# A change to a kernel

A Trainium2 kernel in Tile for eight cores. Each change is traced through the code before it is run; then its result is given, and at the end why.

## The inputs

From the reference program:

~~~python
D_MODEL = 1024
BATCH = 1
SEQ = 1024
DEPTH = 1
DEC_BATCH = 1
DEC_SEQ = 4096
PAST_LEN = 128
HEAD_DIM = 64
N_HEADS = 8
KV_HEADS = 2
GROUP = N_HEADS // KV_HEADS
D_ATTN = N_HEADS * HEAD_DIM
D_KV = KV_HEADS * HEAD_DIM
D_CONV = D_MODEL // 2
CONV_GROUPS = 8
D_MIX = D_ATTN + D_CONV
WINDOW = 128
BLOCK = 128
KEY_SPAN = BLOCK + 2 * WINDOW
CONV_K = 31
CONV_PAD = (CONV_K - 1) // 2
PROJ_WIDTH = D_ATTN + 2 * D_KV + D_ATTN + 2 * D_CONV + D_CONV
SPLITS = (D_ATTN, D_ATTN + D_KV, D_ATTN + 2 * D_KV, 2 * D_ATTN + 2 * D_KV,
          2 * D_ATTN + 2 * D_KV + 2 * D_CONV)
EPS = 1e-6
NEG = -1e30
kernel_name = "hymba_swa_conformer_encoder"
_drawn_inputs = setup_float32
def setup_float32(seed: int = 0) -> dict:
    key = jax.random.key(0)
    ks = jax.random.split(key, 12)
    f32 = jnp.float32
    x_prompt = jax.random.normal(ks[0], (BATCH, SEQ, D_MODEL), f32)
    x_sample = jax.random.normal(ks[1], (DEC_BATCH, DEC_SEQ, D_MODEL), f32)
    norm_g = 1.0 + 0.02 * jax.random.normal(ks[2], (DEPTH, D_MODEL), f32)
    w_in = jax.random.normal(ks[3], (DEPTH, D_MODEL, PROJ_WIDTH), f32) * D_MODEL ** -0.5
    attn_sink = 0.5 * jax.random.normal(ks[4], (DEPTH, N_HEADS), f32)
    dw_w = jax.random.normal(ks[5], (DEPTH, CONV_K, D_CONV), f32) * CONV_K ** -0.5
    dw_b = 0.02 * jax.random.normal(ks[6], (DEPTH, D_CONV), f32)
    conv_ln_g = 1.0 + 0.02 * jax.random.normal(ks[7], (DEPTH, D_CONV), f32)
    conv_ln_b = 0.02 * jax.random.normal(ks[8], (DEPTH, D_CONV), f32)
    w_out = jax.random.normal(ks[9], (DEPTH, D_MIX, D_MODEL), f32) * D_MIX ** -0.5
    final_g = 1.0 + 0.02 * jax.random.normal(ks[10], (D_MODEL,), f32)
    return {"x_prompt": x_prompt, "x_sample": x_sample, "norm_g": norm_g, "w_in": w_in,
            "attn_sink": attn_sink, "dw_w": dw_w, "dw_b": dw_b, "conv_ln_g": conv_ln_g,
            "conv_ln_b": conv_ln_b, "w_out": w_out, "final_g": final_g}
def setup_float32(seed=0):
    import zlib
    import numpy as np
    out = dict(_drawn_inputs(seed))
    spreads = {}
    factors = {'norm_g': 6.787,
     'attn_sink': 8.0,
     'dw_b': 18.662,
     'conv_ln_g': 34.932,
     'conv_ln_b': 35.617,
     'final_g': 8.497}
    for name, (base, spread) in spreads.items():
        noise = np.random.default_rng([zlib.crc32(name.encode()), seed]).standard_normal(out[name].shape)
        drawn = base * np.exp(spread * noise) if base else spread * noise
        out[name] = __import__('jax').numpy.asarray(drawn.astype(out[name].dtype))
    for name, factor in factors.items():
        out[name] = (out[name] * factor).astype(out[name].dtype)
    return out
def setup_inputs():
    return {k: jnp.asarray(v).astype(jnp.bfloat16) for k, v in setup_float32(0).items()}
~~~

## The kernel

This version passes the check below. Lines that stand in the diff are not repeated here, as marked.

~~~python
import numpy as np
from concourse import bass, mybir
BF = mybir.dt.bfloat16
F32 = mybir.dt.float32
ACT = mybir.ActivationFunctionType
ALU = mybir.AluOpType
D = 1024
NB = 5
T = NB * 128
EPS = 1e-6
SEG = (0, 544)
PADT = 704
GROUPS = [list(range(8))]
def input_shard_spec():
    ax = ("core_a", "core_b", "hbm")
    return {"x_prompt": (None, ax, None), "x_sample": (None, ax, None)}
def _tables():
    q = np.arange(128)[:, None]
    j = np.arange(384)[None, :]
    dist = np.abs(q - j + 128)
    far = np.where(dist <= 128, dist, 1e33).astype(np.float32)
    stack = (np.arange(128)[:, None] % 32 == np.arange(32)[None, :]).astype(np.float32)
    ident = np.eye(128, dtype=np.float32)
    edge = np.zeros((8, 2), np.float32)
    edge[0, 0] = -1e30
    edge[7, 1] = -1e30
    return ident, far, stack, edge
def kernel(tc, ins, outs):
    nc = tc.nc
    V, G, A, PE, SP = nc.vector, nc.gpsimd, nc.scalar, nc.tensor, nc.sync
    ident_np, far_np, stack_np, edge_np = _tables()
    ident_d = nc.inline_tensor(ident_np, "k_ident")
    far_d = nc.inline_tensor(far_np, "k_far")
    stack_d = nc.inline_tensor(stack_np, "k_stack")
    edge_d = nc.inline_tensor(edge_np, "k_edge")
    w_in = ins["w_in"][0]
    w_out_d = ins["w_out"][0]
# ... lines 38 to 95 stand in the diff
        V.tensor_scalar(hprm[:], prm[:], 0.5, None, ALU.mult)
        sink = a.tile([128, 8], F32, name="sink")
# ... lines 98 to 113 stand in the diff
            V.tensor_scalar(wst[32 * j:32 * j + 32, :, :], dwT[:, :, j::4], 0.5, None, ALU.mult)
# ... lines 115 to 190 stand in the diff
        G.tensor_copy(kv[:, :, 5, :], kvr6[:, bass.ds(pid + 2, 1), :, 2, :].squeeze(1))
        G.tensor_copy(kv[:, :, 8, :], kvr6[:, bass.ds(pid + 2, 1), :, 0, :].squeeze(1))
        her6 = her[:].rearrange("p s (b e t) -> p s b e t", b=4, e=4)
        G.tensor_copy(h2[:, :, 544:559], her6[:, bass.ds(pid, 1), :, 2, 0:15].squeeze(1))
# ... lines 195 to 245 stand in the diff
            den = wk.tile([128, 8], F32, name="den")
            V.tensor_tensor(den[:], es[:], sm[:], ALU.add)
            V.tensor_scalar(den[:], den[:], 0.5, None, ALU.mult)
# ... lines 249 to 336 stand in the diff
            if tb < 4:
                dst = outs[1][0].rearrange("(r b p) f -> b p r f", r=8, b=4)[tb]
# ... lines 339 to 341 stand in the diff
~~~

## The check

Each version is built for the chip and then run in the instruction-level simulator with its race detector on. The run must end, and the outputs must be finite and agree with the reference within bounds. A version can fail by a data race, a semaphore race, a deadlock, NaN or inf, wrong values, a read of memory that it has not written, or a refusal by the build. The simulator fills memory that was never written with NaN and refuses most reads of bytes that still belong to an earlier tile. Tile gives a tile its slot at its first write; tiles of one tag take their slots in the order in which the code first writes them, while other ready work may be reordered; a deadlock over slots is found when the kernel is built. The race detector takes semaphore waits and drains, with what follows from them, as order. Queue order serves between TensorE's matmuls and transposes, except in the row-tile case below; on another engine it does not order a compute instruction's write after an earlier compute instruction's read, whatever the distance. It also counts as data races, when nothing orders them, two engines on one PSUM bank and 32-partition quadrant, reads included; two matmuls from different row tiles of one tiling mode into one bank and quadrant; and two Pool instructions in which different Q7 cores both read or both write the same 16 partitions, the cores being counted from each operand's start partition. A wait on an engine's compute instruction covers its earlier compute instructions. Most reads of SBUF or PSUM bytes last written under another tensor's name are refused, padding included.

## Change 1, to the kernel above

~~~diff
--- before.py
+++ after.py
@@ -38,58 +38,109 @@
     pid = nc.partition_id()
     from contextlib import ExitStack
     with ExitStack() as top:
-        keep = top.enter_context(tc.sbuf_pool(name="keep", bufs=1))
-        x = keep.tile([128, NB, D], BF, name="x")
-        mixT = keep.tile([128, 8, T], BF, name="mixT")
-        w_out = keep.tile([128, 8, D], BF, name="w_out")
-        fg = keep.tile([128, D], BF, name="fg")
-        identf = keep.tile([128, 128], F32, name="identf")
-        ident = keep.tile([128, 128], BF, name="ident")
-        mhalf = keep.tile([128, 8], F32, name="mhalf")
+        a = top.enter_context(tc.sbuf_pool(name="a", bufs=1))
+        ov = top.enter_context(tc.sbuf_pool(name="ov", bufs=1))
+        wk = top.enter_context(tc.sbuf_pool(name="wk", bufs=2))
         psum = top.enter_context(tc.psum_pool(name="ps", bufs=2))
-        pA = ExitStack()
-        a = pA.enter_context(tc.sbuf_pool(name="a", bufs=1))
-        ov = pA.enter_context(tc.sbuf_pool(name="ov", bufs=1))
-        wk = pA.enter_context(tc.sbuf_pool(name="wk", bufs=2))
-        SP.dma_start(out=identf[:], in_=ident_d[:, :])
+        x = a.tile([128, NB, D], BF, name="x")
+        mixT = a.tile([128, 8, T], BF, name="mixT")
+        w_out = a.tile([128, 8, D], BF, name="w_out")
+        fg = a.tile([128, D], BF, name="fg")
+        ident = a.tile([128, 128], BF, name="ident")
+        mhalf = a.tile([128, 8], F32, name="mhalf")
+        gate = a.tile([128, 8, T], BF, name="gate")
+        hT = a.tile([128, 8, T], BF, name="hT")
+        qT = a.tile([128, 4, T], BF, name="qT")
+        kv = a.tile([128, 2, 9, 128], BF, name="kv")
+        h2 = a.tile([128, 4, PADT], BF, name="h2")
+        def over(shape, dt, name, offset):
+            return ov.tile(shape, dt, name=name, offset=offset)
+        identf = over([128, 128], F32, "identf", 73728)
+        kvr = over([128, 10, 768], BF, "kvr", 53248)
+        her = a.tile([128, 10, 256], BF, name="her")
+        A.dma_start(out=identf[:], in_=ident_d[:, :])
+        ng = a.tile([128, 8], BF, name="ng")
+        G.dma_start(out=ng[:], in_=ins["norm_g"][0].rearrange("(k p) -> p k", p=128))
         for tb in range(4):
             SP.dma_start(out=x[:, tb, :], in_=ins["x_sample"][0, tb * 128:(tb + 1) * 128, :])
         SP.dma_start(out=x[:, 4, :], in_=ins["x_prompt"][0])
-        cols = {"kv": (512, 256), "u": (1280, 1024), "q": (0, 512), "ga": (768, 512), "gc": (2304, 512)}
         w = {}
-        for name in ("kv", "u", "q", "gc", "ga"):
-            c0, n = cols[name]
-            off = {"u": 0, "kv": 16384, "q": 20480}.get(name)
-            w[name] = (a.tile([128, 8, n], BF, name="w_" + name) if off is None
-                       else ov.tile([128, 8, n], BF, name="w_" + name, offset=off))
-        ng = a.tile([128, 8], BF, name="ng")
-        G.dma_start(out=ng[:], in_=ins["norm_g"][0].rearrange("(k p) -> p k", p=128))
-        for name in ("kv", "u", "q", "gc", "ga"):
-            c0, n = cols[name]
-            for h in range(0, n, 512):
-                m = min(512, n - h)
-                SP.dma_start(out=w[name][:, :, h:h + m],
-                             in_=w_in[:, c0 + h:c0 + h + m].rearrange("(k p) n -> p k n", p=128))
-        far = a.tile([128, 384], F32, name="far")
-        G.dma_start(out=far[:], in_=far_d[:, :])
-        stackf = a.tile([128, 32], F32, name="stackf")
-        G.dma_start(out=stackf[:], in_=stack_d[:, :])
-        edge = a.tile([128, 2], F32, name="edge")
-        G.dma_start(out=edge[:], in_=edge_d[bass.ds(pid, 1), :].broadcast_to([128, 2]))
-        dw = a.tile([32, 512], BF, name="dw")
-        G.memset(dw[:], 0.0)
+        offs = {"kv": (512, 256, 16384), "u": (1280, 1024, 0), "ga": (768, 512, 36864), "q": (0, 512, 20480),
+                "gc": (2304, 512, 45056)}
+        for name, (c0, n, off) in offs.items():
+            w[name] = over([128, 8, n], BF, "w_" + name, off)
+        pieces = [("kv", 0, 256), ("u", 512, 512), ("u", 0, 512), ("ga", 0, 512), ("q", 0, 512), ("gc", 0, 512)]
+        for name, h, m in pieces:
+            c0 = offs[name][0]
+            SP.dma_start(out=w[name][:, :, h:h + m],
+                         in_=w_in[:, c0 + h:c0 + h + m].rearrange("(k p) n -> p k n", p=128))
+        SP.dma_start(out=w_out[:], in_=w_out_d.rearrange("(k p) n -> p k n", p=128))
+        V.memset(mhalf[:], -0.5)
+        for s in (0, 9):
+            V.memset(kvr[:, s, :], 0.0)
+            V.memset(her[:, s, :], 0.0)
+        dw = over([32, 512], BF, "dw", 71680)
+        V.memset(dw[:], 0.0)
+        V.memset(h2[:, :, 542:544], 0.0)
+        V.memset(h2[:, :, 702:704], 0.0)
+        he = a.tile([128, 4, 4, 16], BF, name="he")
+        V.memset(he[:], 0.0)
+        onesm = a.tile([128, 128], BF, name="onesm")
+        V.memset(onesm[:], 1.0 / 512)
+        ones1 = a.tile([128, 128], BF, name="ones1")
+        V.memset(ones1[:], 1.0)
+        V.tensor_copy(ident[:], identf[:])
+        ngf = a.tile([128, 8], F32, name="ngf")
+        V.tensor_copy(ngf[:], ng[:])
+        ss = a.tile([128, NB], F32, name="ss")
+        rr = a.tile([128, NB], F32, name="rr")
+        kp = psum.tile([128, 512], F32, name="kp", tag="s", bufs=3)
+        vp = psum.tile([128, 512], F32, name="vp", tag="s", bufs=3)
+        kvp = psum.tile([128, 2, 128], F32, name="kvp", tag="s", bufs=3)
+        for tb in range(NB):
+            junk = wk.tile([128, D], BF, name="junk", tag="t1")
+            A.activation(junk[:], x[:, tb, :], ACT.Square, scale=1.0 / 32, accum_out=ss[:, tb:tb + 1])
+            V.tensor_scalar(ss[:, tb:tb + 1], ss[:, tb:tb + 1], EPS, None, ALU.add)
+            G.tensor_tensor(rr[:, tb:tb + 1], ss[:, tb:tb + 1], mhalf[:, 0:1], ALU.pow)
+            xn = wk.tile([128, D], BF, name="xn", tag="t2")
+            V.tensor_scalar(xn[:], x[:, tb, :], rr[:, tb:tb + 1], None, ALU.mult)
+            tp = psum.tile([128, 8, 128], BF, name="tp", tag="t")
+            for k in range(8):
+                PE.transpose(tp[:, k, :], xn[:, k * 128:(k + 1) * 128], ident[:])
+            tok = slice(tb * 128, (tb + 1) * 128)
+            V.tensor_tensor(hT[:, :, tok], tp[:], ngf[:].unsqueeze(2).broadcast_to([128, 8, 128]), ALU.mult)
+            ko = kp[:, tok] if tb < 4 else kvp[:, 0, :]
+            vo = vp[:, tok] if tb < 4 else kvp[:, 1, :]
+            for k in range(8):
+                PE.matmul(ko, w["kv"][:, k, 0:128], hT[:, k, tok], start=k == 0, stop=k == 7)
+            for k in range(8):
+                PE.matmul(vo, hT[:, k, tok], w["kv"][:, k, 128:256], start=k == 0, stop=k == 7)
+        A.copy(kv[:, 0, 1:5, :].rearrange("p b t -> p (b t)"), kp[:])
+        A.copy(kv[:, 1, 1:5, :].rearrange("p b t -> p (b t)"), vp[:])
+        A.copy(kv[:, :, 7, :], kvp[:])
+        kve = a.tile([128, 2, 3, 128], BF, name="kve")
+        for e, s in enumerate((7, 4, 1)):
+            V.tensor_copy(kve[:, :, e, :], kv[:, :, s, :])
+        with tc.collective(replica_groups=GROUPS, shared_outs=[kvr[:]], sems=1) as cc:
+            inc = cc.remote_dma_broadcast_einops(kvr[:, 1:9, :], kve[:].rearrange("p a b c -> p (a b c)"),
+                                                 remote_sem=cc.sems[0], repeat="R p f -> S p R f")
+            cc.wait_inc(cc.sems[0], inc, acquire=[kvr[:]])
         G.dma_start(out=dw[0:31, :], in_=ins["dw_w"][0])
         prm = a.tile([128, 3, 4], BF, name="prm")
         for i, nm in enumerate(("dw_b", "conv_ln_g", "conv_ln_b")):
             G.dma_start(out=prm[:, i, :], in_=ins[nm][0].rearrange("(b p) -> p b", p=128))
         sinkb = a.tile([128, 8], BF, name="sinkb")
         G.dma_start(out=sinkb[:], in_=ins["attn_sink"][0:1, :].broadcast_to([128, 8]))
+        stackf = a.tile([128, 32], F32, name="stackf")
+        G.dma_start(out=stackf[:], in_=stack_d[:, :])
+        far = over([128, 384], F32, "far", 68608)
+        G.dma_start(out=far[:], in_=far_d[:, :])
+        edge = a.tile([128, 2], F32, name="edge")
+        G.dma_start(out=edge[:], in_=edge_d[bass.ds(pid, 1), :].broadcast_to([128, 2]))
         G.dma_start(out=fg[:], in_=ins["final_g"][None, :].broadcast_to([128, D]))
-        SP.dma_start(out=w_out[:], in_=w_out_d.rearrange("(k p) n -> p k n", p=128))
-        V.tensor_copy(ident[:], identf[:])
-        G.memset(mhalf[:], -0.5)
-        ngf = a.tile([128, 8], F32, name="ngf")
-        V.tensor_copy(ngf[:], ng[:])
+        wq2 = over([128, 8, 4, 2, 64], BF, "wq2", 28672)
+        for g in range(2):
+            G.tensor_copy(wq2[:, :, :, g, :], w["q"][:, :, g * 256:(g + 1) * 256].rearrange("p k (i n) -> p k i n", i=4))
         prmf = a.tile([128, 3, 4], F32, name="prmf")
         V.tensor_copy(prmf[:], prm[:])
         hprm = a.tile([128, 3, 4], F32, name="hprm")
@@ -98,16 +149,9 @@
         V.tensor_copy(sink[:], sinkb[:])
         nsink = a.tile([128, 8], F32, name="nsink")
         V.tensor_scalar(nsink[:], sinkb[:], -1.0, None, ALU.mult)
-        onesm = a.tile([128, 128], BF, name="onesm")
-        G.memset(onesm[:], 1.0 / 512)
-        ones1 = a.tile([128, 128], BF, name="ones1")
-        G.memset(ones1[:], 1.0)
-        bias = a.tile([128, 8, 384], BF, name="bias")
-        for h in range(8):
-            G.tensor_scalar(bias[:, h, :], far[:], -(2.0 ** -(h + 1)), 0.0, ALU.mult, ALU.add)
         stack = a.tile([128, 32], BF, name="stack")
         V.tensor_copy(stack[:], stackf[:])
-        dwT = a.tile([32, 16, 32], BF, name="dwT")
+        dwT = over([32, 16, 32], BF, "dwT", 72704)
         V.transpose(dwT[:].rearrange("p a b -> p (a b)"), dw[:])
         wst = a.tile([128, 16, 8], BF, name="wst")
         for j in range(4):
@@ -115,76 +159,73 @@
         wc = a.tile([128, 128, 32], BF, name="wc")
         G.tensor_tensor(wc[:], stack[:].unsqueeze(1).broadcast_to([128, 128, 32]),
                         wst[:].rearrange("p a k -> p (a k)").unsqueeze(2).broadcast_to([128, 128, 32]), ALU.mult)
-        hT = a.tile([128, 8, T], BF, name="hT")
-        ss = a.tile([128, NB], F32, name="ss")
-        ms = a.tile([128, NB], F32, name="ms")
-        rr = a.tile([128, NB], F32, name="rr")
-        for tb in range(NB):
-            junk = wk.tile([128, D], BF, name="junk", tag="t1")
-            A.activation(junk[:], x[:, tb, :], ACT.Square, accum_out=ss[:, tb:tb + 1])
-            V.tensor_scalar(ms[:, tb:tb + 1], ss[:, tb:tb + 1], 1.0 / D, EPS, ALU.mult, ALU.add)
-            G.tensor_tensor(rr[:, tb:tb + 1], ms[:, tb:tb + 1], mhalf[:, 0:1], ALU.pow)
-            xn = wk.tile([128, D], BF, name="xn", tag="t2")
-            V.tensor_scalar(xn[:], x[:, tb, :], rr[:, tb:tb + 1], None, ALU.mult)
-            tp = psum.tile([128, 8, 128], BF, name="tp", tag="s")
-            for k in range(8):
-                PE.transpose(tp[:, k, :], xn[:, k * 128:(k + 1) * 128], ident[:])
-            V.tensor_tensor(hT[:, :, tb * 128:(tb + 1) * 128], tp[:],
-                            ngf[:].unsqueeze(2).broadcast_to([128, 8, 128]), ALU.mult)
-        wq2 = ov.tile([128, 8, 4, 2, 64], BF, name="wq2", offset=28672)
-        for g in range(2):
-            G.tensor_copy(wq2[:, :, :, g, :], w["q"][:, :, g * 256:(g + 1) * 256].rearrange("p k (i n) -> p k i n", i=4))
-        def proj(wt, c0):
-            ps = psum.tile([128, T], F32, name="mm", tag="mm")
+        bias = [a.tile([128, 8, 384], BF, name="bias%d" % v) for v in range(4)]
+        def build_bias(v):
+            fv = far
+            if v:
+                fv = over([128, 384], F32, "farv%d" % v, 70144)
+                G.tensor_copy(fv[:], far[:])
+                if v & 1:
+                    G.tensor_scalar(fv[:, 0:128], far[:, 0:128], edge[:, 0:1], 0.0, ALU.add, ALU.add)
+                if v & 2:
+                    G.tensor_scalar(fv[:, 256:384], far[:, 256:384], edge[:, 1:2], 0.0, ALU.add, ALU.add)
+            for h in range(8):
+                G.tensor_scalar(bias[v][:, h, :], fv[:], -(2.0 ** -(h + 1)), 0.0, ALU.mult, ALU.add)
+        build_bias(0)
+        def banks(tags):
+            while True:
+                yield from tags
+        def proj(wt, c0, big, small, wait=None):
             for k in range(8):
                 lhsT = wt[:, k, c0:c0 + 128]
-                PE.matmul(ps[:, 0:512], lhsT, hT[:, k, 0:512], start=k == 0, stop=k == 7)
-                PE.matmul(ps[:, 512:640], lhsT, hT[:, k, 512:640], start=k == 0, stop=k == 7)
-            return ps
-        kv = a.tile([128, 2, 9, 128], BF, name="kv")
-        ps = proj(w["kv"], 0)
-        A.copy(kv[:, 0, 1:5, :], ps[:, 0:512].rearrange("p (b t) -> p b t", b=4))
-        A.copy(kv[:, 0, 7, :], ps[:, 512:640])
-        ps = psum.tile([128, T], F32, name="mm", tag="mm")
-        for tb in range(NB):
-            for k in range(8):
-                PE.matmul(ps[:, tb * 128:(tb + 1) * 128], hT[:, k, tb * 128:(tb + 1) * 128], w["kv"][:, k, 128:256],
-                          start=k == 0, stop=k == 7)
-        A.copy(kv[:, 1, 1:5, :], ps[:, 0:512].rearrange("p (b t) -> p b t", b=4))
-        A.copy(kv[:, 1, 7, :], ps[:, 512:640])
-        kve = a.tile([128, 2, 3, 128], BF, name="kve")
-        for e, s in enumerate((7, 4, 1)):
-            G.tensor_copy(kve[:, :, e, :], kv[:, :, s, :])
-        kvr = a.tile([128, 10, 768], BF, name="kvr")
-        her = a.tile([128, 10, 256], BF, name="her")
-        for s in (0, 9):
-            G.memset(kvr[:, s, :], 0.0)
-            G.memset(her[:, s, :], 0.0)
-        with tc.collective(replica_groups=GROUPS, shared_outs=[kvr[:]], sems=1) as cc:
-            inc = cc.remote_dma_broadcast_einops(kvr[:, 1:9, :], kve[:].rearrange("p a b c -> p (a b c)"),
-                                                 remote_sem=cc.sems[0], repeat="R p f -> S p R f")
-            cc.wait_inc(cc.sems[0], inc, acquire=[kvr[:]])
-        h2 = a.tile([128, 4, PADT], BF, name="h2")
-        G.memset(h2[:], 0.0)
-        he = a.tile([128, 4, 4, 16], BF, name="he")
-        G.memset(he[:], 0.0)
+                PE.matmul(big, lhsT, hT[:, k, 0:512], start=k == 0, stop=k == 7)
+                PE.matmul(small, lhsT, hT[:, k, 512:640], start=k == 0, stop=k == 7)
+                yield
+        BUFS = {"m": 2, "p": 1, "s": 3, "t": 2}
+        def bank(tag):
+            return psum.tile([128, 512], F32, name="bk_" + tag, tag=tag, bufs=BUFS[tag])
+        def gates(nm, tags):
+            pp = bank(next(tags) if nm == "ga" else "p")
+            o = 0 if nm == "ga" else 4
+            for i in range(4):
+                pb = bank(next(tags))
+                yield from proj(w[nm], i * 128, pb[:], pp[:, i * 128:(i + 1) * 128])
+                tg = wk.tile([128, 512], BF, name="tg")
+                A.activation(tg[:], pb[:], ACT.Tanh, scale=0.5)
+                V.scalar_tensor_tensor(gate[:, o + i, 0:512], tg[:], 1.0, pb[:], ALU.add, ALU.mult)
+            tg = wk.tile([128, 512], BF, name="tg")
+            A.activation(tg[:], pp[:], ACT.Tanh, scale=0.5)
+            V.scalar_tensor_tensor(gate[:, o:o + 4, 512:640], tg[:].rearrange("p (i t) -> p i t", i=4), 1.0,
+                                   pp[:].rearrange("p (i t) -> p i t", i=4), ALU.add, ALU.mult)
+        def drain(gen):
+            for _ in gen:
+                pass
+        tags = banks(("m", "t", "s"))
+        gpp, vpp = bank("p"), bank("m")
         for b in range(4):
-            gp = proj(w["u"], 512 + b * 128)
-            tg = wk.tile([128, T], BF, name="tg")
-            A.activation(tg[:], gp[:], ACT.Tanh, scale=0.5)
-            vp = proj(w["u"], b * 128)
-            V.scalar_tensor_tensor(h2[:, b, 15:527], tg[:, 0:512], 1.0, vp[:, 0:512], ALU.add, ALU.mult)
-            V.scalar_tensor_tensor(h2[:, b, 559:687], tg[:, 512:640], 1.0, vp[:, 512:640], ALU.add, ALU.mult)
+            gb, vb = bank("t"), bank("s")
+            drain(proj(w["u"], 512 + b * 128, gb[:], gpp[:, b * 128:(b + 1) * 128]))
+            tg = wk.tile([128, 512], BF, name="tg")
+            A.activation(tg[:], gb[:], ACT.Tanh, scale=0.5)
+            drain(proj(w["u"], b * 128, vb[:], vpp[:, b * 128:(b + 1) * 128]))
+            V.scalar_tensor_tensor(h2[:, b, 15:527], tg[:], 1.0, vb[:], ALU.add, ALU.mult)
+        tg = wk.tile([128, 512], BF, name="tg")
+        A.activation(tg[:], gpp[:], ACT.Tanh, scale=0.5)
+        V.scalar_tensor_tensor(h2[:, :, 559:687], tg[:].rearrange("p (i t) -> p i t", i=4), 1.0,
+                               vpp[:].rearrange("p (i t) -> p i t", i=4), ALU.add, ALU.mult)
         for e, o in enumerate((559, 15, 687 - 15, 527 - 15)):
-            G.tensor_copy(he[:, :, e, 0:15], h2[:, :, o:o + 15])
+            V.tensor_copy(he[:, :, e, 0:15], h2[:, :, o:o + 15])
         with tc.collective(replica_groups=GROUPS, shared_outs=[her[:]], sems=1) as cc:
             inc = cc.remote_dma_broadcast_einops(her[:, 1:9, :], he[:].rearrange("p a b c -> p (a b c)"),
                                                  remote_sem=cc.sems[0], repeat="R p f -> S p R f")
             cc.wait_inc(cc.sems[0], inc, acquire=[her[:]])
-        qT = a.tile([128, 4, T], BF, name="qT")
+        drain(gates("ga", tags))
+        qp = bank("p")
         for i in range(4):
-            ps = proj(wq2[:].rearrange("p k i g n -> p k (i g n)"), i * 128)
-            A.mul(qT[:, i, :], ps[:], 0.125)
+            qb = bank(next(tags))
+            drain(proj(wq2[:].rearrange("p k i g n -> p k (i g n)"), i * 128, qb[:], qp[:, i * 128:(i + 1) * 128]))
+            A.mul(qT[:, i, 0:512], qb[:], 0.125)
+        A.mul(qT[:, :, 512:640], qp[:].rearrange("p (i t) -> p i t", i=4), 0.125)
         kvr6 = kvr[:].rearrange("p s (a e t) -> p s a e t", a=2, e=3)
         G.tensor_copy(kv[:, :, 0, :], kvr6[:, bass.ds(pid, 1), :, 1, :].squeeze(1))
         G.tensor_copy(kv[:, :, 6, :], kvr6[:, bass.ds(pid, 1), :, 0, :].squeeze(1))
@@ -195,51 +236,59 @@
         G.tensor_copy(h2[:, :, 0:15], her6[:, bass.ds(pid, 1), :, 3, 0:15].squeeze(1))
         G.tensor_copy(h2[:, :, 687:702], her6[:, bass.ds(pid + 2, 1), :, 0, 0:15].squeeze(1))
         G.tensor_copy(h2[:, :, 527:542], her6[:, bass.ds(pid + 2, 1), :, 1, 0:15].squeeze(1))
-        gate = a.tile([128, 8, T], BF, name="gate")
-        def gates(nm, i):
-            ps = proj(w[nm], i * 128)
-            tg = wk.tile([128, T], BF, name="tg")
-            A.activation(tg[:], ps[:], ACT.Tanh, scale=0.5)
-            V.scalar_tensor_tensor(gate[:, (0 if nm == "ga" else 4) + i, :], tg[:], 1.0, ps[:], ALU.add, ALU.mult)
-        def attention(tb):
-            if tb in (0, 3, 4):
-                bt = wk.tile([128, 8, 384], BF, name="bt")
-                G.tensor_copy(bt[:], bias[:])
-                if tb in (0, 4):
-                    G.tensor_scalar(bt[:, :, 0:128], bias[:, :, 0:128], edge[:, 0:1], 0.0, ALU.add, ALU.add)
-                if tb in (3, 4):
-                    G.tensor_scalar(bt[:, :, 256:384], bias[:, :, 256:384], edge[:, 1:2], 0.0, ALU.add, ALU.add)
-            else:
-                bt = bias
+        st = over([128, 4, 4, PADT], BF, "st", 0)
+        for q in range(4):
+            for j in range(4):
+                SP.dma_start(out=st[32 * j:32 * j + 32, :, q, 0:PADT - 3],
+                              in_=h2[32 * q:32 * q + 32, :, j:j + PADT - 3])
+        for v in (1, 2, 3):
+            build_bias(v)
+        bias_of = (bias[1], bias[0], bias[0], bias[2], bias[3])
+        def attention(tb, fill):
+            bt = bias_of[tb]
             s0 = tb if tb < 4 else 6
+            tok = slice(tb * 128, (tb + 1) * 128)
             nm_ = wk.tile([128, 8], F32, name="nm_")
             sm = wk.tile([128, 8], F32, name="sm")
-            pv = psum.tile([128, 8, 64], F32, name="pv", tag="pv", bufs=1)
-            for i in range(4):
-                ptp = psum.tile([128, 2, 3, 128], BF, name="ptp", tag="pt", bufs=1)
-                sps = []
+            av = wk.tile([128, 8, 64], F32, name="av")
+            def scores(i):
+                ps = []
                 for g in range(2):
-                    sp_ = psum.tile([128, 384], F32, name="sp_", tag="s")
-                    PE.matmul(sp_[:], qT[64 * g:64 * g + 64, i, tb * 128:(tb + 1) * 128],
+                    sp_ = psum.tile([128, 384], F32, name="sp_", tag="s", bufs=3)
+                    PE.matmul(sp_[:], qT[64 * g:64 * g + 64, i, tok],
                               kv[64 * g:64 * g + 64, 0, s0:s0 + 3, :].rearrange("p a t -> p (a t)"),
                               start=True, stop=True)
-                    sps.append(sp_)
+                    ps.append(sp_)
+                out = []
                 for g in range(2):
                     h = 4 * g + i
-                    sp_ = sps[g]
-                    V.tensor_tensor_reduce(sp_[:], sp_[:], bt[:, h, :], -1.0, nsink[:, h:h + 1],
+                    V.tensor_tensor_reduce(ps[g][:], ps[g][:], bt[:, h, :], -1.0, nsink[:, h:h + 1],
                                            ALU.add, ALU.min, nm_[:, h:h + 1])
-                    p = wk.tile([128, 384], BF, name="p", bufs=4)
-                    A.activation(p[:], sp_[:], ACT.Exp, bias=nm_[:, h:h + 1], scale=-1.0, accum_out=sm[:, h:h + 1])
+                    p = wk.tile([128, 384], BF, name="p", bufs=6)
+                    A.activation(p[:], ps[g][:], ACT.Exp, bias=nm_[:, h:h + 1], scale=-1.0, accum_out=sm[:, h:h + 1])
+                    out.append(p)
+                return out
+            nxt = scores(0)
+            yield fill
+            for i in range(4):
+                cur = nxt
+                if i < 3:
+                    nxt = scores(i + 1)
+                yield fill
+                ptv = psum.tile([128, 512], F32, name="ptv", tag="t", bufs=2)
+                pt = ptv[:].bitcast(BF)
+                for g in range(2):
                     for kb in range(3):
-                        PE.transpose(ptp[:, g, kb, :], p[:, kb * 128:(kb + 1) * 128], ident[:])
+                        c = (g * 3 + kb) * 128
+                        PE.transpose(pt[:, c:c + 128], cur[g][:, kb * 128:(kb + 1) * 128], ident[:])
                 pts = wk.tile([128, 2, 3, 128], BF, name="pts")
-                V.tensor_copy(pts[:], ptp[:])
+                (V.tensor_copy if i % 2 else A.copy)(pts[:].rearrange("p g k t -> p (g k t)"), pt[:, 0:768])
+                yield fill
                 for g in range(2):
-                    h = 4 * g + i
                     for kb in range(3):
-                        PE.matmul(pv[:, h, :], pts[:, g, kb, :], kv[:, 1, s0 + kb, 64 * g:64 * g + 64],
-                                  start=kb == 0, stop=kb == 2)
+                        PE.matmul(ptv[:, 384 + 64 * g:448 + 64 * g], pts[:, g, kb, :],
+                                  kv[:, 1, s0 + kb, 64 * g:64 * g + 64], start=kb == 0, stop=kb == 2)
+                A.copy(av[:, i::4, :], ptv[:, 384:512].rearrange("p (g d) -> p g d", g=2))
             es = wk.tile([128, 8], F32, name="es")
             V.tensor_tensor(es[:], nm_[:], sink[:], ALU.add)
             A.activation(es[:], es[:], ACT.Exp)
@@ -249,88 +298,94 @@
             rd = wk.tile([128, 8], F32, name="rd")
             V.reciprocal(rd[:], den[:])
             ao = wk.tile([128, 8, 64], BF, name="ao")
-            V.tensor_tensor(ao[:], pv[:], rd[:].unsqueeze(2).broadcast_to([128, 8, 64]), ALU.mult)
-            aoT = psum.tile([128, 4, 128], BF, name="aoT", tag="pt", bufs=1)
+            G.tensor_tensor(ao[:], av[:], rd[:].unsqueeze(2).broadcast_to([128, 8, 64]), ALU.mult)
+            yield 2 * fill
+            aoT = psum.tile([128, 4, 128], BF, name="aoT", tag="t", bufs=2)
             for i in range(4):
                 PE.transpose(aoT[:, i, :], ao[:].rearrange("p h d -> p (h d)")[:, i * 128:(i + 1) * 128], ident[:])
-            V.tensor_tensor(mixT[:, 0:4, tb * 128:(tb + 1) * 128], aoT[:],
-                            gate[:, 0:4, tb * 128:(tb + 1) * 128], ALU.mult)
-        for i in range(4):
-            gates("ga", i)
-        attention(1)
-        attention(2)
-        sts = [ov.tile([128, 4, PADT], BF, name="st%d" % b, offset=5632 * b) for b in range(4)]
-        for b in range(4):
-            for j in range(4):
-                for q in range(4):
-                    SP.dma_start(out=sts[b][32 * j:32 * j + 32, q, 0:PADT - 3],
-                                 in_=h2[32 * q:32 * q + 32, b, j:j + PADT - 3])
-        hc = a.tile([128, 4, T], BF, name="hc")
-        for b in range(4):
-            ps = psum.tile([128, T], F32, name="mm", tag="mm")
-            for k in range(8):
-                for q in range(4):
-                    PE.matmul(ps[32 * q:32 * q + 32, 0:512], wc[:, (4 * b + q) * 8 + k, :],
-                              sts[b][:, q, 4 * k:4 * k + 512], start=k == 0, stop=k == 7, tile_position=(0, 32 * q))
-                for q in range(4):
-                    PE.matmul(ps[32 * q:32 * q + 32, 512:640], wc[:, (4 * b + q) * 8 + k, :],
-                              sts[b][:, q, 544 + 4 * k:544 + 4 * k + 128], start=k == 0, stop=k == 7,
-                              tile_position=(0, 32 * q))
-            A.activation(hc[:, b, :], ps[:], ACT.Identity, bias=prmf[:, 0, b:b + 1])
-        for i in range(4):
-            gates("gc", i)
-        mean = psum.tile([128, T], F32, name="mm", tag="mm")
-        for b in range(4):
-            PE.matmul(mean[:, 0:512], onesm[:], hc[:, b, 0:512], start=b == 0, stop=b == 3)
-            PE.matmul(mean[:, 512:640], onesm[:], hc[:, b, 512:640], start=b == 0, stop=b == 3)
-        sq = ov.tile([128, 4, T], BF, name="sq", offset=28672)
-        for b in range(4):
-            V.tensor_tensor(hc[:, b, :], hc[:, b, :], mean[:], ALU.subtract)
-            G.tensor_tensor(sq[:, b, :], hc[:, b, :], hc[:, b, :], ALU.mult)
-        var = psum.tile([128, NB], F32, name="var", tag="mm")
-        for tb in range(NB):
+            V.tensor_tensor(mixT[:, 0:4, tok], aoT[:], gate[:, 0:4, tok], ALU.mult)
+        hc = over([128, 4, T], BF, "hc", 68608)
+        def conv():
+            pp = bank("p")
             for b in range(4):
-                PE.matmul(var[:, tb:tb + 1], sq[:, b, tb * 128:(tb + 1) * 128], onesm[:, 0:1], start=b == 0, stop=b == 3)
-        ve = a.tile([128, NB], F32, name="ve")
-        V.tensor_scalar(ve[:], var[:], EPS, None, ALU.add)
-        rs = a.tile([128, NB], F32, name="rs")
-        G.tensor_tensor(rs[:], ve[:], mhalf[:, 0:NB], ALU.pow)
-        rb = psum.tile([128, T], F32, name="mm", tag="mm")
-        for tb in range(NB):
-            dg = wk.tile([128, 128], BF, name="dg")
-            V.tensor_scalar(dg[:], ident[:], rs[:, tb:tb + 1], None, ALU.mult)
-            PE.matmul(rb[:, tb * 128:(tb + 1) * 128], ones1[:], dg[:], start=True, stop=True)
+                pb = bank("m")
+                for k in range(8):
+                    for q in range(4):
+                        PE.matmul(pb[32 * q:32 * q + 32, :], wc[:, (4 * b + q) * 8 + k, :],
+                                  st[:, b, q, 4 * k:4 * k + 512], start=k == 0, stop=k == 7, tile_position=(0, 32 * q))
+                    for q in range(4):
+                        PE.matmul(pp[32 * q:32 * q + 32, b * 128:(b + 1) * 128], wc[:, (4 * b + q) * 8 + k, :],
+                                  st[:, b, q, 544 + 4 * k:544 + 4 * k + 128], start=k == 0, stop=k == 7,
+                                  tile_position=(0, 32 * q))
+                    if k % 2:
+                        yield
+                A.activation(hc[:, b, 0:512], pb[:], ACT.Identity, bias=prmf[:, 0, b:b + 1])
+                A.activation(hc[:, b, 512:640], pp[:, b * 128:(b + 1) * 128], ACT.Identity, bias=prmf[:, 0, b:b + 1])
         rbs = a.tile([128, T], BF, name="rbs")
-        A.copy(rbs[:], rb[:])
-        for b in range(4):
-            z0 = wk.tile([128, T], BF, name="z0", tag="t1")
-            V.tensor_tensor(z0[:], hc[:, b, :], rbs[:], ALU.mult)
-            tz = wk.tile([128, T], BF, name="tz", tag="t2")
-            A.activation(tz[:], z0[:], ACT.Tanh, scale=hprm[:, 1, b:b + 1], bias=hprm[:, 2, b:b + 1])
-            V.tensor_scalar(z0[:], z0[:], prmf[:, 1, b:b + 1], prmf[:, 2, b:b + 1], ALU.mult, ALU.add)
-            V.tensor_tensor(z0[:], z0[:], gate[:, 4 + b, :], ALU.mult)
-            V.scalar_tensor_tensor(mixT[:, 4 + b, :], tz[:], 1.0, z0[:], ALU.add, ALU.mult)
-        attention(0)
-        attention(3)
-        attention(4)
-        pA.close()
-        bp = top.enter_context(tc.sbuf_pool(name="b", bufs=2))
-        for tb in range(NB):
-            every = bp.tile([128, 8, D], BF, name="every", bufs=5)
-            ps = psum.tile([128, D], F32, name="mm", tag="mm")
-            for k in range(8):
-                for n in range(2):
-                    PE.matmul(ps[:, n * 512:(n + 1) * 512], mixT[:, k, tb * 128:(tb + 1) * 128],
-                              w_out[:, k, n * 512:(n + 1) * 512], start=k == 0, stop=k == 7)
-            y = bp.tile([128, D], F32, name="y")
-            V.scalar_tensor_tensor(y[:], ps[:], 0.25, x[:, tb, :], ALU.mult, ALU.add)
-            junk2 = bp.tile([128, D], BF, name="junk2")
-            s2 = bp.tile([128, 3], F32, name="s2")
-            A.activation(junk2[:], y[:], ACT.Square, accum_out=s2[:, 0:1])
-            V.tensor_scalar(s2[:, 1:2], s2[:, 0:1], 1.0 / D, EPS, ALU.mult, ALU.add)
-            G.tensor_tensor(s2[:, 2:3], s2[:, 1:2], mhalf[:, 0:1], ALU.pow)
-            o = bp.tile([128, D], BF, name="o")
-            V.scalar_tensor_tensor(o[:], y[:], s2[:, 2:3], fg[:], ALU.mult, ALU.mult)
+        def conv_norm():
+            mb, mp = bank("m"), bank("p")
+            for b in range(4):
+                PE.matmul(mb[:], onesm[:], hc[:, b, 0:512], start=b == 0, stop=b == 3)
+                PE.matmul(mp[:, 0:128], onesm[:], hc[:, b, 512:640], start=b == 0, stop=b == 3)
+            yield
+            V.tensor_tensor(hc[:, :, 512:640], hc[:, :, 512:640], mp[:, 0:128].unsqueeze(1).broadcast_to([128, 4, 128]),
+                            ALU.subtract)
+            sq = over([128, 4, T], BF, "sq", 28672)
+            for b in range(4):
+                V.tensor_tensor(hc[:, b, 0:512], hc[:, b, 0:512], mb[:], ALU.subtract)
+                (A.activation(sq[:, b, :], hc[:, b, :], ACT.Square) if b % 2 == 0 else
+                 G.tensor_tensor(sq[:, b, :], hc[:, b, :], hc[:, b, :], ALU.mult))
+                for _ in range(4):
+                    yield
+            var = bank("p")
+            for tb in range(NB):
+                for b in range(4):
+                    PE.matmul(var[:, tb:tb + 1], sq[:, b, tb * 128:(tb + 1) * 128], onesm[:, 0:1],
+                              start=b == 0, stop=b == 3)
+            ve = a.tile([128, NB], F32, name="ve")
+            V.tensor_scalar(ve[:], var[:, 0:NB], EPS, None, ALU.add)
+            rs = a.tile([128, NB], F32, name="rs")
+            G.tensor_tensor(rs[:], ve[:], mhalf[:, 0:NB], ALU.pow)
+            for _ in range(6):
+                yield
+            rb, rp = bank("m"), bank("p")
+            for tb in range(NB):
+                dg = wk.tile([128, 128], BF, name="dg")
+                V.tensor_scalar(dg[:], ident[:], rs[:, tb:tb + 1], None, ALU.mult)
+                PE.matmul(rb[:, tb * 128:(tb + 1) * 128] if tb < 4 else rp[:, 0:128], ones1[:], dg[:], start=True, stop=True)
+            A.copy(rbs[:, 0:512], rb[:])
+            A.copy(rbs[:, 512:640], rp[:, 0:128])
+        def conv_out():
+            for b in range(4):
+                z0 = wk.tile([128, T], BF, name="z0", tag="t1")
+                V.tensor_tensor(z0[:], hc[:, b, :], rbs[:], ALU.mult)
+                tz = wk.tile([128, T], BF, name="tz", tag="t2")
+                A.activation(tz[:], z0[:], ACT.Tanh, scale=hprm[:, 1, b:b + 1], bias=hprm[:, 2, b:b + 1])
+                V.tensor_scalar(z0[:], z0[:], prmf[:, 1, b:b + 1], prmf[:, 2, b:b + 1], ALU.mult, ALU.add)
+                V.tensor_tensor(z0[:], z0[:], gate[:, 4 + b, :], ALU.mult)
+                V.scalar_tensor_tensor(mixT[:, 4 + b, :], tz[:], 1.0, z0[:], ALU.add, ALU.mult)
+        ev = {1: (36864, "e0"), 2: (0, "e1"), 0: (16384, "e2"), 3: (36864, "e3"), 4: (0, "e4")}
+        cnt = [0]
+        def output(tb):
+            n_ = cnt[0] % 2
+            cnt[0] += 1
+            every = over([128, 8, D], BF, ev[tb][1], ev[tb][0])
+            y = over([128, D], F32, "y%d" % tb, 53248 + 4096 * n_)
+            o = over([128, D], BF, "o%d" % tb, 61440 + 2048 * n_)
+            s2 = wk.tile([128, 4], F32, name="s2")
+            for n in range(2):
+                ps = bank("m")
+                for k in range(8):
+                    PE.matmul(ps[:], mixT[:, k, tb * 128:(tb + 1) * 128], w_out[:, k, n * 512:(n + 1) * 512],
+                              start=k == 0, stop=k == 7)
+                    yield
+                half = slice(n * 512, (n + 1) * 512)
+                V.scalar_tensor_tensor(y[:, half], ps[:], 0.25, x[:, tb, half], ALU.mult, ALU.add)
+                junk = wk.tile([128, 512], BF, name="junk2")
+                A.activation(junk[:], y[:, half], ACT.Square, scale=1.0 / 32, accum_out=s2[:, n:n + 1])
+            V.tensor_scalar(s2[:, 2:3], s2[:, 0:1], s2[:, 1:2], EPS, ALU.add, ALU.add)
+            G.tensor_tensor(s2[:, 3:4], s2[:, 2:3], mhalf[:, 0:1], ALU.pow)
+            V.scalar_tensor_tensor(o[:], y[:], s2[:, 3:4], fg[:], ALU.mult, ALU.mult)
             with tc.collective(replica_groups=GROUPS, shared_outs=[every[:]], sems=1) as cc:
                 inc = cc.remote_dma_broadcast_einops(every[:], o[:], remote_sem=cc.sems[0], repeat="R p f -> S p R f")
                 cc.wait_inc(cc.sems[0], inc, acquire=[every[:]])
@@ -339,3 +394,36 @@
             else:
                 dst = outs[0][0].rearrange("(r p) f -> p r f", r=8)
             SP.dma_start(out=dst, in_=every[:])
+        def mix(main, filler):
+            for n in main:
+                for _ in range(n):
+                    next(filler, None)
+        def both(g1, g2):
+            live = [g1, g2]
+            while live:
+                for g in list(live):
+                    if next(g, live) is live:
+                        live.remove(g)
+                    else:
+                        yield 1
+        def seq(*gens):
+            for g in gens:
+                for _ in g:
+                    yield 1
+        f = seq(conv())
+        mix(attention(1, 1), f)
+        drain(f)
+        f = both(conv_norm(), gates("gc", banks(("m",))))
+        mix(attention(2, 2), f)
+        drain(f)
+        conv_out()
+        f = seq(output(1), output(2))
+        mix(attention(0, 2), f)
+        drain(f)
+        f = seq(output(0))
+        mix(attention(3, 1), f)
+        drain(f)
+        f = seq(output(3))
+        mix(attention(4, 1), f)
+        drain(f)
+        drain(output(4))
~~~

### Trace

1. The hunks in order.
 - Pools: `keep` and pool `b` go. One `a`, one `ov` and one `wk` live to the end. `ov` holds overlays by byte offset.
 - The norm and k/v projection are fused per token block. PSUM tags become `s` (3), `t` (2), `m` (2) and `p` (1).
 - Collectives: `kvr` moves to `ov`, `her` stays in `a`. Their einops are unchanged.
 - Bias: four prebuilt variants replace `bt`.
 - `proj` writes two banks and yields. `gates`, `conv`, `conv_norm` and `output` are generators interleaved with `attention`.
 - Attention: transposes and the PV product share one bank, `ptv`. `av` goes to SBUF and the division to Pool.
 - Output: `every`, `y` and `o` are overlays, run through `mix`, `seq` and `drain`.

2. PSUM space. `m` 2 + `p` 1 + `s` 3 + `t` 2 = 8 banks of 2 KiB. `tp` is 8·128·2 = 2048 bytes, `ptv` 512·4 = 2048 and `kvp` 1024. Eight banks exist, so the space fits exactly.

3. Overlay map in `ov`, in bytes: `u` 0–16384, `kv` 16384–20480, `q` 20480–28672, `wq2` 28672–36864, `ga` 36864–45056, `gc` 45056–53248, `kvr` 53248–68608, `far` 68608–70144, `farv` 70144–71680, `dw` 71680–72704, `dwT` 72704–73728, `identf` 73728–74240. Later come `st` 0–22528, `hc` 68608–73728, `sq` 28672–33792, `e0`/`e3` 36864–53248, `e1`/`e4` 0–16384, `e2` 16384–32768, `y` 53248–61440 and `o` 61440–65536. Does a later tile land on bytes still wanted? `st` is written after the `u` and `q` projections, `hc` after `build_bias(3)`, `e0` after `gates("gc")`, and `e2` after `var` has read `sq`. Each successor comes later in code than the last reader, so Tile can order it.

4. SBUF sum, padded to 32 bytes.
 - `a`: `x` 10240, `mixT` 10240, `w_out` 16384, `fg` 2048, `gate` 10240, `hT` 10240, `qT` 5120, `kv` 4608, `h2` 5632, `her` 5120, `kve` 1536, `wc` 8192, four biases 24576, `rbs` 1280 and about 2240 of small tiles: 117696.
 - `ov`: 74240.
 - `wk`: `t1` 4096, `t2` 4096, `tg` 2048, `av` 4096, `p` 4608, `pts` 3072, `ao` 2048, `junk2` 2048, `dg` 512, small 384: 27008.
 - Total: 218944. The Trainium skill's SBUF page gives 224 KiB active (229376) and about 208 KiB usable (212992) once the descriptor scratch is reserved. The sum lies between the two, 5952 above the approximate figure. This suspicion stays open as a possible build refusal.

5. Fused norm loop. `kp`, `vp` and `kvp` take the three `s` banks. For tb=0, `ko = kp[:, 0:128]` finishes with `stop` at k=7 before `vo` starts in another bank. At tb=3 the slice is 384:512, at tb=4 `kvp[:, 0, :]` and then `kvp[:, 1, :]`. Each later `start` clears only bits, and the earlier columns in that bank are already complete, so no sum is lost.

6. Norm arithmetic. `scale=1.0 / 32` inside Square gives x²/1024, whose sum is the mean. `EPS` is added in place and `pow` takes −0.5. In `output`, two half sums plus `EPS` enter one `tensor_scalar` with a [P,1] operand. The values agree.

7. Unwritten bytes in `h2`. The memsets cover 542:544 and 702:704. The gates write 15:527 and 559:687. The halos write 0:15, 527:542, 544:559 and 687:702. The union is 0:704. `st` leaves columns 701:704 unwritten. The last tap reads 544+28+128 = 700 exclusive, which stays inside.

8. `ptv`. Transposes fill bf16 columns 0:768, i.e. fp32 columns 0:384, and PV writes 384:512. The copy into `pts` comes before PV through its data. Pool's `ao` reads `av` and `rd` in SBUF, so no Pool operand is in PSUM.

9. `both(conv_norm(), gates("gc", banks(("m",))))`. Question: can the one `p` bank and two `m` banks serve both generators? `both` calls conv_norm, then gates, once per round, and `mix` does not alter that order.
 - conv_norm call 1 writes `mb` (m) and `mp` (p). Calls 2–5 are b=0, 6–9 b=1, 10–13 b=2, 14–17 b=3. Call 18 emits `var = bank("p")` with its matmuls, `ve` and `rs`, then six yields take calls 18–23. Call 24 emits `rb, rp = bank("m"), bank("p")` with the `dg` loop.
 - gates call 1 first writes `pb` for i=0 and `pp` (`bank(next(tags) if nm == "ga" else "p")`, so tag `p`). Eight yields per i: i=0 is calls 1–8, i=1 9–16, i=2 17–24, and i=3 starts at call 25.

10. The resulting first-write order of `m` is `mb`, `pb0`, `pb1`, `pb2`, `rb`, `pb3`: `rb` in round 24, `pb3` in round 25. For `p` it is `mp`, `pp`, `var`, `rp`. For `tg` the gate tiles are `tg0`, `tg1`, `tg2`, `tg3`, and the last `tg` that reads `pp`.

11. Following the waits.
 - `var` needs the only `p` slot, so it waits for the release of `pp`. The last readers of `pp` are `A.activation(tg[:], pp[:], ...)` and the `scalar_tensor_tensor` after it.
 - That activation first-writes the last `tg`, which follows `tg3` in its tag.
 - `tg3` is written by `A.activation(tg[:], pb[:], ACT.Tanh, scale=0.5)` from `pb3`.
 - `pb3` may be first written only after `rb`, since one tag keeps code order.
 - `rb`'s first matmul reads `dg`, made from `rs[:, tb:tb + 1]`. `rs` comes from `ve`, and `ve` reads `var`.

 So `var` → `pp` → last `tg` → `tg3` → `pb3` → `rb` → `dg` → `rs` → `var`.

12. Could reordering open it? The small matmuls of i=3 into `pp` can run early, since they do not need `pb3`. The final read of `pp` still needs its `tg` after `tg3`, and `tg3` needs `pb3`'s data. A second `m` slot does not help: `pb3` waits for `rb` by order, not for want of a bank. The ring is closed on every schedule.

13. Remaining places. `conv` holds `p` for `pp` while `attention(1, 1)` uses only `s` and `t`, and `drain(f)` ends it before `conv_norm`. `output` uses `m` only, in sequence. `e3` follows `e0`'s store, and `e4` follows `e1`'s. Four column tiles share a bank at `tile_position=(0, 32 * q)` in different quadrants, all from row 0. These close.

14. Weighing. The slot ring in steps 9 to 12 follows from exact call counts and does not depend on timing. The space sum of step 4 rests on a limit given only approximately, so it ranks second as a possible refusal. The forecast is a deadlock over the `p`, `m` and `tg` slots, met when the kernel is built.

Verdict before the run: it deadlocks (chance of passing: 7 in 100).

### Result

The version was refused by the build.

~~~text
ValueError: Not enough space for pool "wk" with 26.375 kb per partition, max_allocated=0 in MemoryType.SB. There was 20.40625 kb per partition left
Pool allocated at kernel.py:53
~~~

## Trying a fix

Step 4 left this open. `wk` wants 26.375 kb, its 27008 bytes, and 20.40625 kb, or 20896 bytes, is left: 6112 short. One bias variant is 6144. `bias[0]` fits `ov` 22528 to 28672: `w_q` is last read by the `wq2` copies before it, `st` ends at 22528, and `e2` comes after `attention(2)`.

The refusal hides two more faults. Taking `var` off tag `p` opens the ring of step 11; tag `m` frees it while keeping the interleaving. The variants also add `edge`, -1e30, to `far` before the factor `-(2.0 ** -(h + 1))`, so absent keys on cores 0 and 7 get a large positive bias, where the old code added `edge` after it. Both table entries must therefore be positive.

~~~diff
--- before.py
+++ after.py
@@ -23,6 +23,6 @@
     ident = np.eye(128, dtype=np.float32)
     edge = np.zeros((8, 2), np.float32)
-    edge[0, 0] = -1e30
-    edge[7, 1] = -1e30
+    edge[0, 0] = 1e30
+    edge[7, 1] = 1e30
     return ident, far, stack, edge
 def kernel(tc, ins, outs):
@@ -160,5 +160,6 @@
         G.tensor_tensor(wc[:], stack[:].unsqueeze(1).broadcast_to([128, 128, 32]),
                         wst[:].rearrange("p a k -> p (a k)").unsqueeze(2).broadcast_to([128, 128, 32]), ALU.mult)
-        bias = [a.tile([128, 8, 384], BF, name="bias%d" % v) for v in range(4)]
+        bias = [over([128, 8, 384], BF, "bias0", 22528)]
+        bias += [a.tile([128, 8, 384], BF, name="bias%d" % v) for v in range(1, 4)]
         def build_bias(v):
             fv = far
@@ -338,5 +339,5 @@
                 for _ in range(4):
                     yield
-            var = bank("p")
+            var = bank("m")
             for tb in range(NB):
                 for b in range(4):
~~~

Room for `wk` becomes 27040 bytes against 27008, a margin of 32. Tag `m` now runs `mb`, `pb0`, `pb1`, `pb2`, `var`, `rb`, `pb3`; for its bank `var` waits only for earlier tiles of that tag, and `rp` alone waits for `pp`, which `rb` and `pb3` do not need. The mask is again about -1e30 times the slope. The risks are the thin margin, the added overlay, and a fault in the large rewrite that no run has reached yet. Chance of passing: 70 in 100.

The patched version passed the check.

The run confirms that the three mends together pass; none was tested alone, and the patched version was not run on a chip. The space fault is cured and all four prebuilt variants stay, though `bias[0]` now waits for the `wq2` copies. "again about -1e30 times the slope" is false: the kernel before the change added -1e30 unscaled. "must therefore be positive" is too strong: subtracting `edge` in both lines of `build_bias` would also restore the sign.

## Why change 1 failed

Pools that are open together must fit side by side in the usable SBUF, which the Trainium skill's SBUF page puts at about 208 KiB. Before the change, `pA.close()` released `a`, `ov` and `wk` before pool `b` opened, and the bias took one tile and two `bt` slots, 6144 bytes less than four tiles. The tiles `every`, `y` and `o` of the change lie on bytes of `ov` that other tiles already needed, so they add nothing to its 74240 bytes.

Two further rules apply. Slots of one tag go out in the order of first writes, so a tile must not wait for a release that depends on its own data. An additive mask must reach the scores with the sign that masks, whatever factors come between; the old code added `edge` to a bias that was already scaled.

On a chip. The build refuses this version, so no program exists and nothing reaches a chip.

The trace in hindsight. Step 4 had the size of `wk` right to the byte, but treated an excess over the usable size as merely open, and step 14 ranked it second. The page subtracts the descriptor scratch from 224 KiB, so the larger figure was not available.

The ring of steps 9 to 12 holds by the printed call counts, but no run reached it.

No step tested the sign of the mask. Step 1 noted the four variants without following `edge` through the factor. Wrong values were likely there, but no run showed them.

To carry over. When a change adds or enlarges tiles, moves them between pools or merges pool lifetimes, total the pools that are open together in bytes against the usable SBUF size after the descriptor scratch, and treat an excess as a refusal at allocation. When a mask constant moves from after a multiplication to before it, check the factor's sign.
